# Two-layer transformer with cached attention and a seven-product blocked MLP

A Trainium2 kernel in Tile, and a series of changes to it. Each change is traced through the code, then its result is given.

The kernel runs two layers, each made of `attention`, `wo_phase`, `mlp_up` and `mlp_down`, over eight token tiles and one sample tile. The projections and the MLP split each fp32 operand into a high and a low F32R part, and TensorE forms three of the four cross products into PSUM. `mlp_up` walks 16 blocks of 256 hidden features, builds seven weight operands per block from four quadrants and their differences, and sends seven result tiles per block to DRAM through GpSimd DMAs. `mlp_down` reads them back, again with seven products. Pools are stacked from both sides of SBUF; Tile orders accesses and slot reuse, while `follow` and `behind` add explicit queue-order edges.

## The inputs

The reference program's inputs, by name, type and shape:

~~~text
x_prompt: float32 [1, 1024, 1024]
x_sample: float32 [8, 16, 1024]
cache_k_a: float32 [1, 8, 128, 4, 64]
cache_v_a: float32 [1, 8, 128, 4, 64]
cache_k_b: float32 [8, 128, 4, 64]
cache_v_b: float32 [8, 128, 4, 64]
g_attn: float32 [2, 1024]
g_mlp: float32 [2, 1024]
w_qkv_a: float32 [1, 1024, 1536]
g_q_a: float32 [1, 64]
g_k_a: float32 [1, 64]
sink_a: float32 [1, 16]
w_o_a: float32 [1, 1024, 1024]
g_kv: float32 [1024]
w_kv: float32 [1024, 512]
g_k_b: float32 [64]
w_q_b: float32 [1, 1024, 1024]
g_q_b: float32 [1, 64]
rel_bias_b: float32 [1, 16, 257]
w_o_b: float32 [1, 1024, 1024]
w_up: float32 [2, 1024, 4096]
w_down: float32 [2, 4096, 1024]
~~~

## The kernel

This version passes the check below. Parts that the changes do not touch are left out, as marked.

~~~python
from contextlib import ExitStack, nullcontext
import numpy as np
import concourse.bass as bass
import concourse.tile as tile
from concourse import mybir
F32 = mybir.dt.float32
F32R = mybir.dt.float32r
AF = mybir.ActivationFunctionType
ALU = mybir.AluOpType
AX = mybir.AxisListType
PE = mybir.EngineType.PE
P = 128
D = 1024
KC = D // P
NT = 8
ST = NT
NTILE = NT + 1
H = 16
KV = 4
G = 4
HD = 64
FF = 4096
FB = 256
NFB = FF // FB
SIDE = (0, 1, 6, 2, 3, 4, 5)
HB = 11
RORDER = (0, 1, 5, 2, 3, 6, 4)
EPS = 1e-6
BIG = 1e30
NREL = 257
SLOPES = [float(np.float32(2.0) ** np.float32(-8.0 * h / H)) for h in range(1, H + 1)]
C_BA = 0
C_SA = 256
C_SL2 = 544
C_SLS = 560
C_OH = 564
C_W = 568
def shape_constants():
# ... lines 39 to 47 left out
    for hh in range(4):
        for b in range(2):
            r = slice(b * 64 + hh * 16, b * 64 + hh * 16 + 16)
            sa[r, b * P : (b + 1) * P] = P + i[:, None] - np.arange(P)[None, :]
            sa[r, 256 + b * 16 : 256 + b * 16 + 16] = np.abs(i[:, None] - i[None, :])
# ... lines 53 to 58 left out
def halves(t):
    return [t[:, 0:4], t[:, 4:8]]
class Build:
    def __init__(self, tc, ins, outs):
        self.tc = tc
        self.nc = tc.nc
        self.ins = ins
        self.outs = outs
    def psum(self, role, shape, name):
        pool, tag = self.roles[role]
        return pool.tile(shape, F32, tag=tag, name=name)
    def psum_pools(self, st, name, banks, roles):
        pools = {}
        for tag, (bufs, _) in banks.items():
            pools[tag] = st.enter_context(
                self.tc.tile_pool(
                    name=f"ps_{name}_{tag}", bufs=bufs, space=bass.MemoryType.PSUM,
                    reuse_waits="tile",
                )
            )
        self.roles = {r: (pools[t], t) for r, t in roles.items()}
    def pool(self, st, name, bufs=1, side=None):
        return st.enter_context(
            self.tc.tile_pool(name=name, bufs=bufs, side=side, reuse_waits="tile")
        )
    def pad(self, st, name, n, side=None):
        self.pool(st, name, side=side).tile([P, n], F32, tag="pad", name="pad")
    def split(self, hi, lo, src, hi_eng="act", lo_eng="dve"):
        nc = self.nc
        if hi_eng == "act":
            a = nc.scalar.copy(hi, src)
        elif hi_eng == "pool":
            a = nc.gpsimd.tensor_copy(hi, src)
        else:
            a = nc.vector.tensor_copy(hi, src)
        e = nc.vector if lo_eng == "dve" else nc.gpsimd
        return a, e.tensor_tensor(lo, src, hi.bitcast(F32), ALU.subtract)
    def raw(self, shape):
        self.nraw += 1
        pool, tag = self.raws[self.nraw % len(self.raws)]
        return pool.tile(shape, F32, tag=tag, name=tag, bufs=2)
    def load_block(self, dst, w, n0, g, ks=range(0, KC, 2), first=False):
        nc = self.nc
        wr = w.rearrange("(k p) n -> p k n", p=P)
        for k0 in ks:
            raw = self.raw([P, 2, 512])
            step = 1 if first else 2
            for k in range(0, 2, step):
                self.gate = nc.sync.dma_start(
# ... lines 108 to 110 left out
    def load_wo(self, dst, w, half, ks):
        for k in ks:
            raw = self.raw([P, D])
            r0 = (half * 4 + k) * P
            self.nc.sync.dma_start(raw, w[r0 : r0 + P, :])
            self.split(dst[:, 0, k, :], dst[:, 1, k, :], raw, "pool" if "G" in self.engs else "act", lo_eng="pool" if "w" in self.engs else "dve")
    def eng(self, c):
        return self.nc.gpsimd if c in self.engs else self.nc.vector
    def wo_proj(self, ps, oh, ol, w, nn, ks=range(4)):
        nc = self.nc
        for k in ks:
            nc.tensor.matmul(ps, oh[:, k, :], w[:, 0, k, nn], start=(k == 0), stop=False)
            nc.tensor.matmul(ps, oh[:, k, :], w[:, 1, k, nn], start=False, stop=False)
            nc.tensor.matmul(ps, ol[:, k, :], w[:, 0, k, nn], start=False, stop=(k == 3))
    def split_g(self, hi, lo, raw, g, k0, first=False):
        nc = self.nc
        for k in range(raw.shape[1]):
# ... lines 128 to 135 left out
    def wslot(self, kc=KC, n=512):
        self.nw += 1
        return self.wa[(self.nw + 1) % 2].tile([P, 2, kc, n], F32R, tag="w", name="w")
    def stats(self, small, junk, x, t):
        nc = self.nc
        ssq = small.tile([P, 1], F32, tag="xssq", name="xssq")
        nc.scalar.activation(junk, x, AF.Square, accum_out=ssq)
        nc.vector.tensor_scalar(self.vx[:, t : t + 1], ssq, 1.0 / D, EPS, ALU.mult, ALU.add)
# ... lines 144 to 151 left out
    def proj(self, ps, ah, al, w, ks=range(KC)):
        nc = self.nc
        for k in ks:
            a, b = ah[k // 4][:, k % 4, :], al[k // 4][:, k % 4, :]
            nc.tensor.matmul(ps, a, w[:, 0, k, :], start=(k == 0), stop=False)
            nc.tensor.matmul(ps, a, w[:, 1, k, :], start=False, stop=False)
            nc.tensor.matmul(ps, b, w[:, 0, k, :], start=False, stop=(k == KC - 1))
    def q_stage1(self, work, small, ps, t, nb, fold):
# ... lines 160 to 162 left out
        qr = work.tile([P, 8, HD], F32, tag="qr", name="qr", bufs=self.qrb)
        nc.scalar.activation(qn, ps3, AF.Square)
        nc.scalar.copy(qr, ps3)
        ssq = small.tile([P, 8], F32, tag="qssq", name="qssq")
        nc.vector.tensor_reduce(ssq, qn, AX.X, ALU.add)
        ms = small.tile([P, 8], F32, tag="qms", name="qms")
# ... lines 169 to 174 left out
        rs = small.tile([P, 8], F32, tag="qrs", name="qrs")
# ... lines 176 to 178 left out
    def q_stage2(self, qpool, qr, t):
        pt = self.transpose_pairs(qr, 4)
        qT = qpool.tile([P, 2, G, P], F32R, tag="qT", name="qT", bufs=2)
# ... lines 182 to 191 left out
    def transpose_pairs(self, x, n):
        pt = self.psum("q", [P, n, P], "ps_q")
        xf = x.rearrange("p h d -> p (h d)")
        for i in range(n):
            self.nc.tensor.transpose(pt[:, i, :], xf[:, i * P : (i + 1) * P], self.ident)
        return pt
    def stack(self, src, even, odd):
        a, b = slice(0, 64), slice(64, 128)
        self.split(even[a], even[b], src[a])
        self.split(odd[b], odd[a], src[b])
    def kv_stage1(self, work, small, ps, t, gk, gq8, gkq8, vst, kout, vout):
        nc = self.nc
        ps3 = ps[:, 0:256].rearrange("p (h d) -> p h d", d=HD)
        kw = work.tile([P, 2, KV, HD], F32, tag="kw", name="kw")
# ... lines 206 to 217 left out
        ssq = small.tile([P, KV], F32, tag="kssq", name="kssq")
        nc.vector.tensor_reduce(ssq, kn, AX.X, ALU.add)
        ms = small.tile([P, KV], F32, tag="kms", name="kms")
        nc.vector.tensor_scalar(ms, ssq, self.ex[:, t : t + 1], 1.0 / HD, ALU.add, ALU.mult)
        rs = small.tile([P, KV], F32, tag="krs", name="krs")
# ... lines 223 to 230 left out
    def k_stack(self, work, kn, gq8):
        nc = self.nc
        ks = work.tile([P, KV, HD], F32, tag="ks", name="ks")
        nc.vector.tensor_tensor(ks, kn, gq8.unsqueeze(1).to_broadcast([P, KV, HD]), ALU.mult)
        return ks
# ... lines 236 to 249 left out
    def p_split(self, apool, get):
        nc = self.nc
        pt = self.psum("t", [P, G, P], "ps_tr")
        for i in range(G):
            nc.tensor.transpose(pt[:, i, :], get(i), self.ident)
        pth = apool.tile([P, G * P], F32R, tag="pth", name="pth")
        ptl = apool.tile([P, G * P], F32R, tag="ptl", name="ptl")
        self.split(pth, ptl, pt.rearrange("p h q -> p (h q)"))
        return pth, ptl
    def pv_mm(self, pv, v, pts, first, last):
        self.nc.tensor.matmul(pv, v, pts[0], start=first, stop=False)
        self.nc.tensor.matmul(pv, v, pts[1], start=False, stop=last)
# ... lines 262 to 269 left out
    def pv_store(self, apool, pv, dst, j):
        nc = self.nc
        t = apool.tile([P, 512], F32, tag="pvt", name="pvt", bufs=2)
# ... lines 273 to 278 left out
    def pv_out(self, apool, pv, oT, j):
        nc = self.nc
        t = apool.tile([64, 2, 2, P], F32, tag="pvt", name="pvt", bufs=1)
# ... lines 282 to 290 left out
    def score_a(self, apool, small, t, j, qT, probs):
        nc = self.nc
        t0 = max(0, t - 1)
        W = (t - t0 + 1) * P
        bias = self.cst[:, C_BA + 256 - W : C_BA + 256]
        mn = small.tile([P, G], F32, tag="mn", name="mn")
        l = small.tile([P, G], F32, tag="l", name="l")
        p = apool.tile([P, G, 256], F32, tag="p", name="p", bufs=self.pb)
# ... lines 299 to 325 left out
    def sink_norm(self, small, nm, sink, l, n):
        nc = self.nc
        sd = small.tile([P, G], F32, tag="sd", name="sd")[:, :n]
        nc.vector.tensor_tensor(sd, nm, sink, ALU.add)
        se = small.tile([P, G], F32, tag="se", name="se")[:, :n]
        nc.scalar.activation(se, sd, AF.Exp)
        nc.vector.tensor_tensor(l, l, se, ALU.add)
        li = small.tile([P, G], F32, tag="li", name="li")[:, :n]
        self.mark = nc.vector.reciprocal(li, l)
        return li
    def score_b(self, apool, small, t, j, qT, probs):
# ... lines 337 to 342 left out
        l = small.tile([P, G, 2], F32, tag="l", name="l")
        li = small.tile([P, G], F32, tag="li", name="li")
        def mm(out, i, sl, n):
            for v in range(2):
                nc.tensor.matmul(
                    out, qT[:, i, :], self.KT[:, sl : sl + n, j, v, :],
                    start=(v == 0), stop=(v == 1),
                )
        for i2 in range(0, G, 2):
# ... lines 352 to 363 left out
            mn = small.tile([P, 2, 2], F32, tag="mnb", name="mnb")
# ... lines 365 to 376 left out
            for i in range(2):
                h = i2 + i
                p = apool.tile([P, 640], F32, tag="p", name="p", bufs=self.pb)
# ... lines 380 to 399 left out
    def score_w(self, apool, small, t, j, qT, probs):
# ... lines 401 to 404 left out
        W = nk * P
        ps = []
        l = small.tile([P, G], F32, tag="l", name="l")
        li = small.tile([P, G], F32, tag="li", name="li")
        for i2 in range(0, G, 2):
# ... lines 410 to 416 left out
            mn = small.tile([P, 2, 2], F32, tag="mnb", name="mnb")
# ... lines 418 to 427 left out
            for i in range(2):
                h = i2 + i
                p = apool.tile([P, 640], F32, tag="p", name="p", bufs=self.pb)
# ... lines 431 to 443 left out
    def spill_sample(self, layer, nb, qTs):
        for j in range(2):
            self.nc.sync.dma_start(
                self.qT8d[layer][2 * nb + j], qTs[j].rearrange("p h q -> p (h q)").bitcast(F32)
            )
    def unit(self, up, small, layer, bp, j, v8, gq8, cache_k, cache_v):
        nc = self.nc
        kc = up.tile([P, 2, HD], F32, tag="kc", name="kc")
        nc.sync.dma_start(kc, cache_k[2 * bp : 2 * bp + 2, :, j, :].rearrange("b k d -> k b d"))
        vc = up.tile([P, 2, P], F32R, tag="vc", name="vc")
        vh, vl = vc[:, :, 0:HD], vc[:, :, HD:P]
        vr = up.tile([P, 2, HD], F32, tag="vr", name="vr")
        nc.sync.dma_start(vr, cache_v[2 * bp : 2 * bp + 2, :, j, :].rearrange("b k d -> k b d"))
        qu = up.tile([P, 2, P], F32R, tag="qu", name="qu")
# ... lines 458 to 461 left out
        kb = up.tile([P, 288], F32R, tag="kb", name="kb")
# ... lines 463 to 467 left out
        else:
            bias = up.tile([P, 288], F32, tag="ub", name="ub")
# ... lines 470 to 480 left out
        else:
            ks = up.tile([P, 2, P], F32R, tag="uks", name="uks")
# ... lines 483 to 495 left out
        mn = small.tile([P, 1], F32, tag="smn", name="smn")
        pn = up.tile([P, P], F32, tag="pn", name="pn")
        nc.gpsimd.memset(pn, 0.0)
        p = up.tile([P, 288], F32, tag="sp", name="sp") if layer == 0 else bias
        l = small.tile([P, 1], F32, tag="sl", name="sl")
# ... lines 501 to 507 left out
        else:
            nc.vector.tensor_tensor_reduce(s, s, bias, 1.0, BIG, ALU.add, ALU.min, mn)
            nc.scalar.activation(p, s, AF.Exp, bias=mn, scale=-1.0, accum_out=l)
            li = small.tile([P, 1], F32, tag="sli", name="sli")
# ... lines 512 to 520 left out
        pts = up.tile([P, 2, 2, P], F32R, tag="pts", name="pts")
# ... lines 522 to 533 left out
        t = up.tile([64, 2, P], F32, tag="uot", name="uot")
        nc.scalar.copy(t, po[64:P])
        nc.vector.tensor_tensor(t, po[0:64], t, ALU.add)
        so = up.tile([P, 2, 32], F32, tag="so", name="so")
# ... lines 538 to 544 left out
    def load_gvec(self, pool, g, tag, mul=None):
        t = pool.tile([P, HD], F32, tag=tag, name=tag)
        self.nc.sync.dma_start(t, g.partition_broadcast(P))
        if mul is not None:
            self.nc.vector.tensor_scalar(t, t, mul, None, ALU.mult)
        return t
    def x_in(self, t):
        return self.xp_in[t * P : (t + 1) * P, :] if t < NT else self.xs_in
    def norm(self, small, junk, x):
        nc = self.nc
        ssq = small.tile([P, 1], F32, tag="mssq", name="mssq")
        nc.scalar.activation(junk, x, AF.Square, accum_out=ssq)
        ms = small.tile([P, 1], F32, tag="mms", name="mms")
        nc.vector.tensor_scalar(ms, ssq, 1.0 / D, EPS, ALU.mult, ALU.add)
        rs = small.tile([P, 1], F32, tag="mrs", name="mrs")
        nc.gpsimd.tensor_tensor(rs, ms, self.mhalf[:, 0:1], ALU.pow)
        return nc.vector.scalar_tensor_tensor(x, x, rs, self.gb, ALU.mult, ALU.mult)
    def wo_phase(self, layer, sx, x8, wo):
        nc = self.nc
        with ExitStack() as st:
# ... lines 565 to 569 left out
            def O(t, z):
# ... lines 571 to 573 left out
                if len(xs) % 5 < 2:
                    xs[t] = self.rawp.tile([P, D], F32, tag="raw", name="x")
                else:
                    xs[t] = work.tile([P, D], F32, tag="x", name="x", bufs=3)
# ... lines 578 to 582 left out
            def second():
                self.last = work.tile([P, 4, P], F32, tag="o2", name="o2")
                return self.last
            def load_o(t, z):
                o = work.tile([P, 4, P], F32, tag=f"o{z}", name="o")
                self.load_halves(layer, 1, t, o, second, nc.vector)
                oh = work.tile([P, 4, P], F32R, tag=f"oh{z}", name="oh")
                ol = work.tile([P, 4, P], F32R, tag=f"ol{z}", name="ol")
                self.split(oh, ol, o)
                osp[t] = oh, ol
            def M(t):
# ... lines 594 to 601 left out
                if t not in self.kept:
                    self.norm(small, work.tile([P, D], mybir.dt.bfloat16, tag="junk", name="junk"), x)
            def turn(src, dst, c, d):
                ps = self.psum("n", [P, 4, P], "ps_n")
                for k in range(4):
                    nc.tensor.transpose(ps[:, k, :], src[:, k * P : (k + 1) * P], self.ident)
                self.split(dst[0][:, d, c], dst[1][:, d, c], ps)
            def S(i):
                x1, x2 = xs[i], xs[i + NT // 2]
                s = self.sums() if i else self.sums0
                tt = nc.gpsimd.tensor_tensor
                tt(s[0], x2[:, lo], x2[:, hi], ALU.add)
                tt(s[1], s[0], x1[:, lo], ALU.subtract)
                tt(s[2], x1[:, lo], x2[:, lo], ALU.subtract)
                tt(s[3], x1[:, hi], s[1], ALU.subtract)
                return [x1[:, lo], x1[:, hi], x2[:, hi], *s]
            def T(i, src):
                c = slice(i * P, i * P + P)
                for p in (0, 1, 2, 3, 4, 5, 6):
                    turn(src[p], sx[p], c, slice(0, 4))
            order = WO_ORDER[layer]
            ready, pend = set(), []
# ... lines 624 to 627 left out
            for n, t in enumerate(order):
# ... lines 629 to 636 left out
                if t == ST:
                    def sample():
                        for h in range(2):
                            turn(xs[ST][:, h * 512 : h * 512 + 512], x8, slice(0, P), slice(4 * h, 4 * h + 4))
                    pend.append(sample)
                elif (t + 4) % NT in ready:
                    i = t % 4
# ... lines 644 to 646 left out
    def combos(self, a11, a12, a21, a22, s):
        tt = self.nc.vector.tensor_tensor
        tt(s[0], a21, a22, ALU.add)
        tt(s[1], s[0], a11, ALU.subtract)
        tt(s[3], a12, s[1], ALU.subtract)
        tt(s[2], a11, a21, ALU.subtract)
    def mm3(self, ps, ah, al, bh, bl, first, last):
        mm = self.nc.tensor.matmul
        a = mm(ps, ah, bh, start=first, stop=False, skip_group_check=True)
        mm(ps, ah, bl, start=False, stop=False, skip_group_check=True)
        return a, mm(ps, al, bh, start=False, stop=last, skip_group_check=True)
    def behind(self, a, b):
        self.tc.add_manual_dep(b.ins, a.ins.name, AFTER, reason="order")
    def follow(self, a, b):
        if self.pe is not None:
            self.behind(self.pe, a)
        self.pe = b
    def up_pools(self, st, layer):
        sx = [None] * 8
        for p in (6, 2, 3, 5, 7, 4, 1, 0):
            pool = self.pool(st, f"h{p}_{layer}", side="right")
            shape = [P, KC, P] if p == 7 else [P, 4, NT // 2 * P]
            sx[p] = [pool.tile(shape, F32R, tag=f"sx{v}", name="sx") for v in range(2)]
        qp = self.pool(st, f"uq{layer}", side="right")
        rp = self.pool(st, f"ur{layer}", side="right")
        return sx[:7], sx[7], (qp, rp)
    def up_raw(self, layer, pools, b):
        rp = pools[1]
        wu = self.ins["w_up"][layer].rearrange("(h k p) n -> h p k n", h=2, p=P)
        raw = []
        for h in range(2):
            r = rp.tile([P, 4, FB], F32, tag="r", name="ru", bufs=3)
            self.nc.sync.dma_start(r, wu[h, :, :, b * FB : (b + 1) * FB])
            raw.append(r)
        return raw
    def mlp_up(self, layer, sx, x8, rp, raw0):
        nc = self.nc
        tt = nc.vector.tensor_tensor
        with ExitStack() as st:
            self.psum_pools(
# ... lines 687 to 689 left out
            groups = [[f"t0{n}" for n in (1, 2, 0, 3)] + ["q00", "q01"], ["t11", "t12"], ["t10", "t13"], ["q10", "q11"]]
            home = {}
            for n, tags in enumerate(groups):
                wp = self.pool(st, f"uw{n}_{layer}")
                home.update((t, wp) for t in tags)
            hp = self.pool(st, f"uh{layer}")
            def weights(b):
                raw = self.up_raw(layer, rp, b) if b else raw0
                quad = []
                for h in range(2):
                    q = [
                        take(f"q{b % 2}{v}") if h else rp[0].tile([P, 4, FB], F32R, tag=f"q{v}", name="wq")
                        for v in range(2)
                    ]
                    self.split(q[0], q[1], raw[h])
                    quad.append(q)
                b11, b12 = raw[0][:, :, 0:P], raw[0][:, :, P:FB]
                b21, b22 = raw[1][:, :, 0:P], raw[1][:, :, P:FB]
                t = b11, b22, b12, b21
                tt(t[0], b12, b11, ALU.subtract)
                tt(t[2], b22, b12, ALU.subtract)
                tt(t[1], b22, t[0], ALU.subtract)
                tt(t[3], b21, t[1], ALU.subtract)
                ts = [None] * 4
                for n in (1, 2, 0, 3):
                    w = take(f"t{b % 2}{n}")
                    self.split(w[:, 0], w[:, 1], t[n])
                    ts[n] = w[:, 0], w[:, 1]
                q = lambda h, n: [quad[h][v][:, :, n * P : n * P + P] for v in range(2)]
                return quad, [q(0, 0), q(1, 0), q(1, 1), ts[3], ts[0], ts[1], ts[2]]
            def act(t, src):
                a = nc.scalar.activation(t, src, AF.Relu)
                nc.scalar.activation(t, t, AF.Square)
                return a
            def sample(quad):
                s8 = self.psum("s", [P, FB], "ps_s8")
                z = []
                for h in range(2):
                    for k in range(4):
                        kk = h * 4 + k
                        z.append(self.mm3(
                            s8, x8[0][:, kk], x8[1][:, kk], quad[h][0][:, k], quad[h][1][:, k],
                            kk == 0, kk == KC - 1,
                        ))
                self.follow(z[0][0], z[-1][1])
                h8 = hp.tile([P, FB], F32, tag="h8", name="h8")
                self.marks = [act(h8, s8)]
                return h8
            def turn(b, h8):
                t8 = self.psum("t", [P, 2, P], "ps_t8")
                for h in range(2):
                    nc.tensor.transpose(t8[:, h], h8[:, h * P : h * P + P], self.ident)
                h8t = hp.tile([P, 2, 2, P], F32R, tag="h8t", name="h8t")
                self.split(h8t[:, 0], h8t[:, 1], t8)
                nc.gpsimd.dma_start(self.h8d[b], h8t.bitcast(F32))
            def tokens(blk, quad, ws, e, c, with_sample):
                w = c.stop - c.start
                v = [z[:, c] for z in e]
                def product(ps, p, first, last):
                    (wh, wl), (sh, sl) = ws[p], sx[SIDE[p]]
                    z = [
                        self.mm3(
                            ps, wh[:, k], wl[:, k], sh[:, k, c], sl[:, k, c],
                            first and k == 0, last and k == 3,
                        )
                        for k in range(4)
                    ]
                    self.follow(z[0][0], z[-1][1])
                X = self.psum("x", [P, 512], "ps_x")[:, 0:w]
                Y = self.psum("y", [P, 512], "ps_y")[:, 0:w]
                Z = self.psum("z", [P, 512], "ps_z")[:, 0:w]
                product(X, 0, True, True)
                nc.scalar.copy(v[0], X)
                product(Z, 1, True, True)
                tt(v[0], Z, v[0], ALU.add)
                act(v[0], v[0])
                product(X, 5, False, True)
                nc.scalar.copy(v[1], X)
                if with_sample:
                    h8 = sample(quad)
                product(X, 6, False, True)
                a = nc.scalar.copy(v[3], X)
                product(Y, 4, True, True)
                b = tt(v[3], Y, v[3], ALU.add)
                if with_sample:
                    self.marks += [a, b]
                act(v[3], v[3])
                product(X, 3, False, True)
                act(v[2], X)
                if with_sample:
                    turn(blk, h8)
                product(Y, 2, False, True)
                tt(v[1], Y, v[1], ALU.add)
                act(v[1], v[1])
            def wtile(tag):
                return home[tag].tile([P, 4, FB] if tag[0] == "q" else [P, 2, 4, P], F32R, tag=tag, name="w")
            new = {t: wtile(t) for tags in groups for t in tags}
            take = lambda tag: new.pop(tag) if tag in new else wtile(tag)
            self.pe = None
            for b in range(NFB):
                quad, ws = weights(b)
                e = [hp.tile([P, 512], F32, tag="h", name="hc", bufs=HB) for _ in range(4)]
                if b == 0:
                    tokens(b, quad, ws, e, slice(0, 256), False)
                    tokens(b, quad, ws, e, slice(256, 512), True)
                else:
                    tokens(b, quad, ws, e, slice(0, 512), True)
                s = [hp.tile([P, 512], F32, tag="h", name="hs", bufs=HB) for _ in range(3)]
                self.combos(*e, [s[0], s[1], e[2], s[2]])
                for p, z in enumerate((e[0], e[1], e[3], s[0], s[1], e[2], s[2])):
                    nc.gpsimd.dma_start(self.hd[b // 4][:, p, b % 4], z)
    def mlp_down(self, layer, out):
        nc = self.nc
        tt = nc.vector.tensor_tensor
        wd = self.ins["w_down"][layer].rearrange("(b h p) n -> h p b n", h=2, p=P)
        with ExitStack() as st:
# ... lines 806 to 811 left out
            def fresh(tag):
                shape, dt = kinds[tag[0]]
                return homes[tag].tile(shape, dt, tag=tag, name=tag)
            slots = {}
            def place(name, *tags, side=None):
                pool = self.pool(st, f"d{name}{layer}", side=side)
                for t in tags:
                    homes[t] = pool
                    slots[t] = fresh(t)
            def take(tag):
                return slots.pop(tag) if tag in slots else fresh(tag)
            for n, tags in enumerate((("p0",), ("w2",), ("s2",), ("r5", "r6"), ("h8",), ("s1",), ("w1",), ("s0",))):
                place(f"e{n}_", *tags, side="right")
            place("a", "w0", "r1")
            place("b", "r2")
            place("c", "r3")
            place("d", "r4")
            xp = self.pool(st, f"dx{layer}")
            xs = {}
            for t in range(NT // 2, NT):
                xs[t] = xp.tile([P, D], F32, tag=f"x{t}", name="x")
            self.bias_tiles(xp)
            xp.tile([P, 504], F32, tag="pad", name="pad")
            place("g", "r0")
            yp = self.pool(st, f"dy{layer}")
            for t in (ST, 0, 1):
                xs[t] = yp.tile([P, D], F32, tag=f"x{t}", name="x")
            yp = self.pool(st, f"dz{layer}")
            for t in (2, 3):
                xs[t] = yp.tile([P, D], F32, tag=f"x{t}", name="x")
            self.pe = self.sp = None
            self.nr = 0
            def take_raw():
                self.nr += 1
                return take(f"r{RORDER[(self.nr - 1) % 7]}")
            N = [slice(0, 512), slice(512, 1024)]
            ns = NFB // 4
            count = 0
            for s in range(ns):
                b = [[None, None], [None, None]]
                svs = {}
                def load(dst, src):
                    a = nc.sync.dma_start(dst, src)
                    if s == 0:
                        if self.sp is not None:
                            self.behind(self.sp, a)
                        self.sp = a
                def load_b(h, n):
                    r = take_raw()
                    load(r, wd[h, :, s * 4 : s * 4 + 4, N[n]])
                    b[h][n] = r
                def load_s(p):
                    nonlocal count
                    z = take(f"s{count % 3}")
                    svs[p] = z, f"w{(count + (count >= 9) + (count >= 16)) % 3}"
                    count += 1
                    load(z[:, 1].bitcast(F32), self.hd[s][:, p])
                def wsplit(p, src):
                    w = take(svs[p][1])
                    self.cut = self.split(w[:, 0], w[:, 1], src)
                    return w[:, 0], w[:, 1]
                def ssplit(p):
                    z = svs[p][0]
                    self.cut = self.split(z[:, 0], z[:, 1], z[:, 1].bitcast(F32))
                    return z[:, 0], z[:, 1]
                def load_x(*ts):
                    for t in ts if s == 0 else ():
                        load(xs[t], self.xd[t])
                if layer == 0 and s == 1:
                    self.prep_bias(self.dp)
                def load_h():
                    h8 = take("h8")
                    for q in range(4):
                        load(h8[:, q].bitcast(F32), self.h8d[s * 4 + q])
                    return h8
                def early(n):
                    return self.tc.high_priority(n) if s == 0 else nullcontext()
# ... lines 889 to 902 left out
                load_x(*range(NT // 2, NT))
                def product(banks, w, sv, first, done):
                    for i in range(4):
                        c = slice(i * P, i * P + P)
# ... lines 907 to 914 left out
                        done(i)
                def sample(ps, w, h, first, last):
                    z = [
                        self.mm3(
# ... lines 919 to 924 left out
                def add(t, n, ps):
                    tt(xs[t][:, N[n]], ps, xs[t][:, N[n]], ALU.add)
                def store(t):
                    if s == ns - 1:
                        nc.sync.dma_start(out(t), xs[t])
                bank = lambda role: self.psum(role, [P, 512], f"ps_{role}")
                X = [bank("x") for _ in range(4)]
# ... lines 932 to 948 left out
                Z = [bank("y") for _ in range(4)]
# ... lines 950 to 963 left out
                Y = [bank("y") for _ in range(4)]
# ... lines 965 to 970 left out
                def third(i):
                    add(i, 1, Y[i])
                    store(i)
# ... lines 974 to 988 left out
                def fourth(i):
                    add(i + 4, 0, X[i])
                    store(i + 4)
                product(X, w, sv, False, fourth)
    def bias_tiles(self, pool):
        self.tb = pool.tile([H, NREL], F32, tag="tb", name="tb")
        self.fr = pool.tile([H, 384], F32, tag="fr", name="fr")
        self.big = pool.tile([P, KV, 288], F32, tag="big", name="big")
    def prep_bias(self, dp):
        nc = self.nc
        with ExitStack() as st:
# ... lines 1000 to 1005 left out
            fd = dp.tile([H, 384], F32, tag="fd", name="fd")
            nc.sync.dma_start(fd, fr)
            rd = dp.tile([H, P, 384], F32, tag="rd", name="rd")
            nc.sync.dma_start(rd, fd[0:H].unsqueeze(1).to_broadcast([H, P, 384]))
            ra = rd[0:H]
            def fsrc(h, off, n, nh, hs, w):
                return bass.AP(
                    tensor=ra.tensor, offset=ra.offset + h * P * 384 + 127 + off,
                    ap=[[383, n], [hs * P * 384, nh], [1, w]],
                )
# ... lines 1016 to 1023 left out
            self.biasSd = dp.tile([KV, P, 288], F32, tag="biasSd", name="biasSd")
            nc.sync.dma_start(self.biasSd[0:KV].rearrange("j p c -> p j c"), big)
    def load_gains(self, pool):
        nc, I = self.nc, self.ins
        g = pool.tile([5 * KC, P], F32, tag="pvt", name="g", bufs=1)
# ... lines 1029 to 1033 left out
    def turn_gains(self, g):
        nc = self.nc
        ps = self.psum("m", [P, 5 * KC], "ps_g")
        nc.tensor.transpose(ps, g, self.ident[0 : 5 * KC, 0 : 5 * KC])
        nc.vector.tensor_copy(self.gcol, ps)
    def token_scales(self, t, need_r):
# ... lines 1040 to 1043 left out
        if need_r:
            nc.gpsimd.tensor_tensor(
                self.rx[:, t : t + 1], self.vx[:, t : t + 1], self.mhalf[:, 0:1], ALU.pow
            )
    def run(self):
        nc, tc = self.nc, self.tc
        I = self.ins
# ... lines 1051 to 1057 left out
        with ExitStack() as top:
            cp = self.pool(top, "const")
            self.pad(top, "edge", 104, "right")
            dp = top.enter_context(tc.tile_pool(name="dram", bufs=1, space=bass.MemoryType.DRAM))
            self.dp = dp
            def const(shape, name):
                return cp.tile(shape, F32, tag=name, name=name)
            eye = cp.tile([P, P], F32, tag="eye", name="eye")
            nc.sync.dma_start(eye, I["eye"])
            self.identr = cp.tile([P, P], F32R, tag="identr", name="identr")
# ... lines 1068 to 1076 left out
            def dram(shape, name):
                return dp.tile(shape, F32, tag=name, name=name)
            self.oTd = [
                [
                    [dram([P, 2 if t < NT and CFG[l]["o2"] else 1, 4, P], f"oTd{l}_{b}_{t}")
                     for t in range(NTILE)]
                    for b in range(2)
# ... lines 1084 to 1087 left out
            self.hTd = [dram([P, 2, KC, P], f"hTd{t}") for t in range(NTILE)]
            self.hd = [dram([P, 7, 4, 512], f"hd{n}") for n in range(NFB // 4)]
            self.h8d = [dram([P, 2, 2, P], f"h8d{n}") for n in range(NFB)]
            self.qT8d = [[dram([P, 512], f"qT8d{l}_{j}") for j in range(KV)] for l in range(2)]
            self.o2 = [c["o2"] for c in CFG]
# ... lines 1093 to 1101 left out
            for layer in range(2):
                with ExitStack() as st:
                    low = st.enter_context(ExitStack())
                    self.rawp = self.pool(low, f"raw{layer}", 2)
                    self.wa = [self.pool(low, f"wa{layer}")]
                    self.nw = 0
                    keep = self.pool(low, f"keep{layer}")
                    self.gb = keep.tile([P, D], F32, tag="gb", name="gb")
                    self.sums = lambda: [
                        keep.tile([P, 512], F32, tag=f"s{n}", name="s") for n in range(4)
# ... lines 1112 to 1114 left out
                    with ExitStack() as more:
                        self.wa.append(self.pool(more, f"wb{layer}"))
                        wo = self.attention(layer)
                    sx, x8, rp = self.up_pools(st, layer)
                    raw0 = self.up_raw(layer, rp, 0)
                    self.wo_phase(layer, sx, x8, wo)
                    low.close()
                    self.mlp_up(layer, sx, x8, rp, raw0)
                self.mlp_down(layer, y if layer else lambda t: self.xd[t])
    def sinks(self, ring):
        nc, I = self.nc, self.ins
        self.cst = ring.tile([P, C_W], F32, tag="cst", name="cst")
        nc.sync.dma_start(self.cst, I["consts"])
        self.sink = ring.tile([P, H], F32, tag="sink", name="sink")
        nc.sync.dma_start(self.sink, I["sink_a"][0].partition_broadcast(P))
        self.nsink = ring.tile([P, H], F32, tag="nsink", name="nsink")
        nc.vector.tensor_scalar(self.nsink, self.sink, -1.0, None, ALU.mult)
        self.ssink = ring.tile([P, KV], F32, tag="ssink", name="ssink")
        for i in range(G):
            oh, sv = self.cst[:, C_OH + i : C_OH + i + 1], self.sink[:, i : H : G]
            if i == 0:
                nc.vector.tensor_scalar(self.ssink, sv, oh, None, ALU.mult)
            else:
                nc.vector.scalar_tensor_tensor(self.ssink, sv, oh, self.ssink, ALU.mult, ALU.add)
        self.snsink = ring.tile([P, KV], F32, tag="snsink", name="snsink")
        nc.vector.tensor_scalar(self.snsink, self.ssink, -1.0, None, ALU.mult)
    def attention(self, layer):
        nc, I = self.nc, self.ins
        A = layer == 0
# ... lines 1144 to 1158 left out
        with ExitStack() as st:
# ... lines 1160 to 1171 left out
            self.scratch = lambda s, d, n: work.tile(s, d, tag="scr", name=n, bufs=2)
# ... lines 1173 to 1175 left out
            self.nraw = 1
            self.raws = [(self.rawp, "raw")]
            if cfg["rx"]:
                self.raws += [(ring, "raw2")]
            self.qrb = cfg["qrb"]
            self.KT = kvp.tile([P, NT, KV, 2, P], F32R, tag="KT", name="KT")
            self.VS = kvp.tile([P, NT, KV, P], F32R, tag="VS", name="VS")
            v8 = kvp.tile([P, KV, P], F32R, tag="v8", name="v8")
            hts, qTs, qss, kss, probs, oTs, xr = {}, {}, {}, {}, {}, {}, {}
            x_src = self.x_in if A else lambda t: self.xd[t]
            def X(t):
                if A and t == ST:
                    xr[t] = apool.tile([P, D], F32, tag="qT", name="x", bufs=2)
                elif A:
                    xr[t] = work.tile([P, D], F32, tag="x", name="x", bufs=2)
                elif t == ST:
                    nb = cfg["bias_bufs"]
                    x = ring.tile([P, G, 256], F32, tag="biasB", name="x", bufs=nb)
                    xr[t] = x.rearrange("p g k -> p (g k)")
                else:
                    xr[t] = self.rawp.tile([P, D], F32, tag="raw", name="x")
                nc.sync.dma_start(xr[t], x_src(t))
            def N(t, at="h"):
                x = xr.pop(t)
                if at == "h":
                    hh = hpool.tile([P, 2, 4, P], F32R, tag="hh", name="hh")
                    hl = hpool.tile([P, 2, 4, P], F32R, tag="hl", name="hl")
                    hh, hl = ([z[:, 0], z[:, 1]] for z in (hh, hl))
                elif at == "p" and A:
                    hh = apool.tile([P, 2, 4, P], F32R, tag="p", name="hh", bufs=cfg["p_bufs"])
                    hl = apool.tile([P, 2, 4, P], F32R, tag="p", name="hl", bufs=cfg["p_bufs"])
                    hh, hl = ([z[:, 0], z[:, 1]] for z in (hh, hl))
                elif at == "pt":
                    hh = [apool.tile([P, 4, P], F32R, tag="pth", name="hh") for _ in range(2)]
                    hl = [apool.tile([P, 4, P], F32R, tag="ptl", name="hl") for _ in range(2)]
                else:
                    n = cfg["p_bufs"]
                    hh = [apool.tile([P, 4, P], F32R, tag="p", name="hh", bufs=n) for _ in range(2)]
                    hl = [apool.tile([P, 4, P], F32R, tag="p", name="hl", bufs=n) for _ in range(2)]
# ... lines 1215 to 1220 left out
            def spill(t):
                for z in range(2):
                    c = slice(4 * z, 4 * z + 4)
                    for v in range(2):
                        d = nc.sync.dma_start(self.hTd[t][:, v, c], hts[t][v][z].bitcast(F32))
                        if t in (0, 1, ST):
                            self.behind(self.gate, d)
            def R(t):
                hh = hpool.tile([P, 2, 4, P], F32R, tag="hh", name="hh")
                hl = hpool.tile([P, 2, 4, P], F32R, tag="hl", name="hl")
                for z, tl in enumerate((hh, hl)):
                    src = self.hTd[t][:, z].rearrange("p (a k) q -> p a k q", a=2)
                    nc.sync.dma_start(tl.bitcast(F32), src)
                hts[t] = [hh[:, 0], hh[:, 1]], [hl[:, 0], hl[:, 1]]
            def chunks(t, w, done, role):
                ps = []
                def chunk(k):
                    if k == 0:
                        ps.append(self.psum(role, [P, 512], "ps_mm"))
                    self.proj(ps[0], *hts[t], w(), [k])
                    if k == KC - 1:
                        done(ps[0])
                return [lambda k=k: chunk(k) for k in range(KC)]
            def K1(t, role="m"):
                def done(ps):
                    ko, vo = self.kv_out[layer].get(t, (None, None))
                    vst = self.VS[:, t] if t < NT else v8
                    kss[t] = self.kv_stage1(work, small, ps, t, gk, gq8, gkq8, vst, ko, vo)
                return chunks(t, lambda: wkv, done, role)
            def K2(t):
                if t < NT:
                    self.k_transpose(kss.pop(t), [self.KT[:, t, :, v] for v in range(2)])
                else:
                    kt8 = self.rawp.tile([P, KV, P], F32R, tag="raw", name="kt8")
                    self.k_transpose(kss.pop(t), [kt8])
                    nc.sync.dma_start(self.kT8d[layer], kt8.bitcast(F32))
            def Q1(t, nb, role="m"):
                def done(ps):
                    qss[t] = self.q_stage1(work, small, ps, t, nb, A)
                return chunks(t, lambda: wq[nb], done, role)
            def Q2(t, nb):
                r = self.q_stage2(apool, qss.pop(t), t)
                if t == ST:
                    self.spill_sample(layer, nb, r)
                else:
                    qTs[t, 2 * nb], qTs[t, 2 * nb + 1] = r
# ... lines 1267 to 1286 left out
            def O(g, pv):
# ... lines 1288 to 1291 left out
                if j % 2 == 0:
                    oTs[t] = work.tile([P, 4, P], F32, tag="oT", name="oT")
# ... lines 1294 to 1302 left out
                def fill(i):
                    i, m = (i - 1, n) if n >= cfg["lead"] else (i, n + 1)
                    for f in fills[max(0, len(fills) * i // m) : max(0, len(fills) * (i + 1) // m)]:
                        f()
# ... lines 1307 to 1323 left out
            def U(n):
                j, bp = n // 4, n % 4
                return self.unit(up, small, layer, bp, j, v8, gq8, ck, cv)
            def second():
                self.last = self.scratch([P, 4, P], F32, "o2")
                return self.last
            def WO(t, half):
# ... lines 1331 to 1333 left out
                if kind == 0:
                    oh = work.tile([P, 4, P], F32R, tag="ks", name="oh")
                    ol = work.tile([P, 4, P], F32R, tag="kw", name="ol")
                elif kind == 1:
                    oh = work.tile([P, 4, P], F32R, tag="qr", name="oh", bufs=self.qrb)
                    ol = work.tile([P, 4, P], F32R, tag="qr", name="ol", bufs=self.qrb)
                else:
                    oh = hpool.tile([P, 4, P], F32R, tag="hh", name="oh")
                    ol = hpool.tile([P, 4, P], F32R, tag="hl", name="ol")
                self.split(oh, ol, o, "pool" if "O" in self.engs else "act", "pool" if "o" in self.engs else "dve")
                home = cfg["xt"].get(("AB"[half], t))
                if home == "x":
                    xt = work.tile([P, D], F32, tag="x", name="xo", bufs=2)
                elif home in ("hh", "hl"):
                    xt = hpool.tile([P, D], F32, tag=home, name="xo")
                else:
                    xt = self.rawp.tile([P, D], F32, tag="raw", name="xo")
# ... lines 1351 to 1366 left out
            def bias_b(j):
                b = ring.tile([P, G, 256], F32, tag="biasB", name="biasB", bufs=cfg["bias_bufs"])
                nc.sync.dma_start(b, self.fsrc(j * G, 0, P, G, 1, 256))
                nc.vector.memset(b[0:64, :, 192:256], BIG)
                self.biasB[j] = b
# ... lines 1372 to 1408 left out
            gkq8 = ring.tile([P, HD], F32, tag="gkq", name="gkq")
# ... lines 1410 to 1419 left out
            def run(fs):
                for f in fs:
                    f()
            def weave(*fs):
                for z in zip(*fs):
                    run(z)
# ... lines 1426 to 1466 left out
            def prefetch(g):
                for c, t in plan.get(g, ()):
                    if c in "AB":
                        pre[c, t] = WO(t, "AB".index(c))
# ... lines 1471 to 1479 left out
            def NX(t):
                N(t)
                if t + 1 < NT:
                    X(t + 1)
            def loads(g):
                for n, at in enumerate(cfg["ld"]):
                    for i in range(4):
                        if at[i] == g:
                            load(n, i)
# ... lines 1489 to 1563 left out
TAIL = [
# ... lines 1565 to 1582 left out
WO_PRIO = 600
AFTER = mybir.DependencyInfo(mybir.DependencyClass.NoSync, mybir.DependencyReason.DATA)
EARLY = (300, 150, 110, 90)
WO_ORDER = [[0, 4, 1, 5, 2, 6, 3, 7, ST], [0, 4, 1, 5, 6, 2, 7, 3, ST]]
CFG = [
# ... lines 1588 to 1592 left out
TC_KW = dict(schedule_with_timeline_sim=True)
_INS = [
# ... lines 1595 to 1598 left out
_OUTS = [
# ... lines 1600 to 1610 left out
def kernel(**inputs):
# ... lines 1612 to 1618 left out
    for name, a in given.items():
        arrays[f"in_{name}"] = a
        ins[name] = nc.dram_tensor(
# ... lines 1622 to 1624 left out
    for i, (shape, dtype) in enumerate(_OUTS):
        dt = mybir.dt.from_np(np.dtype(dtype))
        outs.append(nc.dram_tensor(f"out_{i}", shape, dt, kind="ExternalOutput").ap())
# ... lines 1628 to 1632 left out
~~~

## The check

Each version is built for the chip and then run in the instruction-level simulator with its race detector on. The run must end, and the outputs must be finite and agree with the reference within bounds. A version can fail by a data race (a PSUM bank conflict among them), a semaphore race, a deadlock, NaN or inf, wrong values, a read of memory that it has not written, or a refusal by the build. The simulator fills memory that was never written with NaN and refuses most reads of bytes that still belong to an earlier tile. Tile gives a tile its slot at its first write; tiles of one tag take their slots in the order in which the code first writes them, while other ready work may be reordered; a deadlock over slots is found when the kernel is built.

## Change 1, to the kernel above

This one passes the check and is taken as given; some later changes start from it.

~~~diff
--- before.py
+++ after.py
@@ -24,6 +24,7 @@
 NFB = FF // FB
 SIDE = (0, 1, 6, 2, 3, 4, 5)
 HB = 11
+EARLY_BLOCKS = 2
 RORDER = (0, 1, 5, 2, 3, 6, 4)
 EPS = 1e-6
 BIG = 1e30
@@ -693,12 +694,13 @@
                 wp = self.pool(st, f"uw{n}_{layer}")
                 home.update((t, wp) for t in tags)
             hp = self.pool(st, f"uh{layer}")
+            qe = self.pool(st, f"ue{layer}", side="right")
             def weights(b):
                 raw = self.up_raw(layer, rp, b) if b else raw0
                 quad = []
                 for h in range(2):
                     q = [
-                        take(f"q{b % 2}{v}") if h else rp[0].tile([P, 4, FB], F32R, tag=f"q{v}", name="wq")
+                        take(f"q{b % 2}{v}") if h else (qe if b == 1 else rp[0]).tile([P, 4, FB], F32R, tag=f"q{v}", name="wq")
                         for v in range(2)
                     ]
                     self.split(q[0], q[1], raw[h])
~~~

## Change 2, on top of change 1

~~~diff
--- before.py
+++ after.py
@@ -680,7 +680,21 @@
             self.nc.sync.dma_start(r, wu[h, :, :, b * FB : (b + 1) * FB])
             raw.append(r)
         return raw
-    def mlp_up(self, layer, sx, x8, rp, raw0):
+    def up_first(self, layer, pools):
+        tt = self.nc.gpsimd.tensor_tensor
+        raw = self.up_raw(layer, pools, 0)
+        q = [pools[0].tile([P, 4, FB], F32R, tag=f"q{v}", name="wq") for v in range(2)]
+        self.split(q[0], q[1], raw[0], "act", "pool")
+        both = pools[1].tile([P, 4, FB], F32, tag="r", name="rt", bufs=3)
+        b11, b12 = raw[0][:, :, 0:P], raw[0][:, :, P:FB]
+        b21, b22 = raw[1][:, :, 0:P], raw[1][:, :, P:FB]
+        t = b11, both[:, :, 0:P], b12, both[:, :, P:FB]
+        tt(t[0], b12, b11, ALU.subtract)
+        tt(t[1], b22, t[0], ALU.subtract)
+        tt(t[3], b21, t[1], ALU.subtract)
+        tt(t[2], b22, b12, ALU.subtract)
+        return raw, q, t
+    def mlp_up(self, layer, sx, x8, rp, first):
         nc = self.nc
         tt = nc.vector.tensor_tensor
         with ExitStack() as st:
@@ -696,14 +710,18 @@
             hp = self.pool(st, f"uh{layer}")
             qe = self.pool(st, f"ue{layer}", side="right")
             def weights(b):
-                raw = self.up_raw(layer, rp, b) if b else raw0
+                raw, q0, t0 = first if b == 0 else (self.up_raw(layer, rp, b), None, None)
+                lo = "dve" if b else "pool"
                 quad = []
                 for h in range(2):
+                    if h == 0 and b == 0:
+                        quad.append(q0)
+                        continue
                     q = [
                         take(f"q{b % 2}{v}") if h else (qe if b == 1 else rp[0]).tile([P, 4, FB], F32R, tag=f"q{v}", name="wq")
                         for v in range(2)
                     ]
-                    self.split(q[0], q[1], raw[h])
+                    self.split(q[0], q[1], raw[h], lo_eng=lo)
                     quad.append(q)
                 b11, b12 = raw[0][:, :, 0:P], raw[0][:, :, P:FB]
                 b21, b22 = raw[1][:, :, 0:P], raw[1][:, :, P:FB]
@@ -715,7 +733,7 @@
                 ts = [None] * 4
                 for n in (1, 2, 0, 3):
                     w = take(f"t{b % 2}{n}")
-                    self.split(w[:, 0], w[:, 1], t[n])
+                    self.split(w[:, 0], w[:, 1], t[n], lo_eng=lo)
                     ts[n] = w[:, 0], w[:, 1]
                 q = lambda h, n: [quad[h][v][:, :, n * P : n * P + P] for v in range(2)]
                 return quad, [q(0, 0), q(1, 0), q(1, 1), ts[3], ts[0], ts[1], ts[2]]
@@ -788,18 +806,28 @@
             new = {t: wtile(t) for tags in groups for t in tags}
             take = lambda tag: new.pop(tag) if tag in new else wtile(tag)
             self.pe = None
-            for b in range(NFB):
-                quad, ws = weights(b)
-                e = [hp.tile([P, 512], F32, tag="h", name="hc", bufs=HB) for _ in range(4)]
-                if b == 0:
-                    tokens(b, quad, ws, e, slice(0, 256), False)
-                    tokens(b, quad, ws, e, slice(256, 512), True)
-                else:
-                    tokens(b, quad, ws, e, slice(0, 512), True)
-                s = [hp.tile([P, 512], F32, tag="h", name="hs", bufs=HB) for _ in range(3)]
+            halves = [slice(0, 256), slice(256, 512)]
+            def htile(name):
+                return hp.tile([P, 512], F32, tag="h", name=name, bufs=HB)
+            def finish(b, e):
+                s = [htile("hs") for _ in range(3)]
                 self.combos(*e, [s[0], s[1], e[2], s[2]])
                 for p, z in enumerate((e[0], e[1], e[3], s[0], s[1], e[2], s[2])):
                     nc.gpsimd.dma_start(self.hd[b // 4][:, p, b % 4], z)
+            begun = []
+            for b in range(EARLY_BLOCKS):
+                quad, ws = weights(b)
+                e = [htile("hc") for _ in range(4)]
+                tokens(b, quad, ws, e, halves[0], False)
+                begun.append((b, quad, ws, e))
+            for b, quad, ws, e in begun:
+                tokens(b, quad, ws, e, halves[1], True)
+                finish(b, e)
+            for b in range(EARLY_BLOCKS, NFB):
+                quad, ws = weights(b)
+                e = [htile("hc") for _ in range(4)]
+                tokens(b, quad, ws, e, slice(0, 512), True)
+                finish(b, e)
     def mlp_down(self, layer, out):
         nc = self.nc
         tt = nc.vector.tensor_tensor
@@ -1118,10 +1146,10 @@
                         self.wa.append(self.pool(more, f"wb{layer}"))
                         wo = self.attention(layer)
                     sx, x8, rp = self.up_pools(st, layer)
-                    raw0 = self.up_raw(layer, rp, 0)
+                    first = self.up_first(layer, rp)
                     self.wo_phase(layer, sx, x8, wo)
                     low.close()
-                    self.mlp_up(layer, sx, x8, rp, raw0)
+                    self.mlp_up(layer, sx, x8, rp, first)
                 self.mlp_down(layer, y if layer else lambda t: self.xd[t])
     def sinks(self, ring):
         nc, I = self.nc, self.ins
~~~

The change adds `up_first`, which prepares part of block 0's weights on GpSimd before `wo_phase`, and runs the first token halves of two blocks before their second halves. Two things are to be checked: whether the `HB` slots of tag `h` cover both open blocks, and whether the `t` that `weights(0)` splits holds each difference of the original `w_up` values.

`EARLY_BLOCKS` is 2, so the first loop takes 8 `hc` tiles of tag `h`. `finish(0, e)` takes 3 more, which makes 11, and `HB` is 11. The three `hs` tiles of `finish(1, e)` wait for slots of block 0, freed by its `combos` and its seven GpSimd stores. Those need only block 0's two halves, so the slots suffice.

Call the original quadrants A, B, C, E for `b11`, `b12`, `b21`, `b22`. `up_first` writes in place: the halves of `raw[0]` become B−A and E−B, and the other two differences go to `both`. `weights(0)` unpacks these as `t0` but never reads `t0`. It rebinds `t = b11, b22, b12, b21` and runs the four subtractions again on the changed `raw[0]`.

`t[0]` becomes (E−B)−(B−A) where B−A is needed. `t[2]` becomes E−(E−B) = B instead of E−B, `t[1]` 2B−A instead of E−B+A, and `t[3]` C−2B+A instead of C−E+B−A. They feed products 4, 6, 5 and 3, so `v[1]`, `v[2]` and `v[3]` of block 0 are wrong in both layers and reach `hd`.

Verdict: it gives wrong values.

Result: the version gave wrong values.

~~~text
output 0 (1, 1024, 1024): relative error 9.194e-01 (under 2e-2 is asked for); farthest at (0, 389, 969): 9.3115873336792 for -1.8046995401382446
output 1 (8, 16, 1024): relative error 2.068e-06 (under 2e-2 is asked for); farthest at (7, 1, 784): 1.7067606449127197 for 1.7067852020263672
output 2 (1, 1, 128, 4, 64): relative error 4.467e-07 (under 2e-2 is asked for); farthest at (0, 0, 58, 1, 12): -2.8925559520721436 for -2.892559051513672
output 3 (1, 1, 128, 4, 64): relative error 4.934e-07 (under 2e-2 is asked for); farthest at (0, 0, 102, 1, 16): 3.4338486194610596 for 3.4338455200195312
output 4 (1, 512, 4, 64): relative error 6.033e-01 (under 2e-2 is asked for); farthest at (0, 110, 1, 13): -3.1988484859466553 for -0.027339715510606766
[cut]
~~~

## Change 3, to the kernel above

~~~diff
--- before.py
+++ after.py
@@ -687,7 +687,7 @@
                 st, f"up{layer}", dict(x=(2, 1), z=(2, 1), y=(2, 1), s=(1, 1), t=(1, 1)),
                 dict(x="x", y="y", z="z", s="s", t="t"),
             )
-            groups = [[f"t0{n}" for n in (1, 2, 0, 3)] + ["q00", "q01"], ["t11", "t12"], ["t10", "t13"], ["q10", "q11"]]
+            groups = [["t10", "t13"], [f"t0{n}" for n in (1, 2, 0, 3)] + ["q00", "q01"], ["t11", "t12"], ["q10", "q11"]]
             home = {}
             for n, tags in enumerate(groups):
                 wp = self.pool(st, f"uw{n}_{layer}")
@@ -822,9 +822,9 @@
                 return slots.pop(tag) if tag in slots else fresh(tag)
             for n, tags in enumerate((("p0",), ("w2",), ("s2",), ("r5", "r6"), ("h8",), ("s1",), ("w1",), ("s0",))):
                 place(f"e{n}_", *tags, side="right")
+            place("c", "r3")
             place("a", "w0", "r1")
             place("b", "r2")
-            place("c", "r3")
             place("d", "r4")
             xp = self.pool(st, f"dx{layer}")
             xs = {}
~~~

The change moves the pool for `t10` and `t13` to the front of `groups` in `mlp_up`, and places `r3` before `w0`, `r1` and `r2` in `mlp_down`. Two things are to be checked: whether each moved weight tile's first write waits only on earlier tiles that can be released without it, and whether the ordered first loads in `mlp_down` can all get their bytes.

Each `t` or `q` tile takes 4 KiB. Counted from the end of `const`, `t10` and `t13` now lie at 0–8 KiB of the left stack, `t00` to `t03` with `q00` and `q01` at 8–32, `t11` and `t12` at 32–40; `q10`, `q11` and `uh` stay put. Under them lay `low`'s pools, beginning with `raw` and `wa`. `low.close()` precedes `mlp_up`, and the readers of those tiles belong to `attention` and `wo_phase`. Neither can read a weight made inside `mlp_up`, so every moved first write waits on work that finishes without it.

In `mlp_down`, `r3` is loaded as 4 × 512 floats, 8 KiB, and starts at 0: exactly `t10` and `t13`. `w0`, `r1` and `r2` shift up 8 KiB, the same distance as the `t0`, `q0`, `t11` and `t12` tiles beneath them. `r4` and all later pools keep their offsets, since the sum is unchanged. So each first write waits on the same weight tiles as in the kernel that builds: `r3` on products 4 and 3 of block 15, `r2` on products 5 and 6. No first load gains a new wait.

Verdict: it passes the check.

Result: the version passed the check.

## Change 4, on top of change 1

~~~diff
--- before.py
+++ after.py
@@ -788,18 +788,28 @@
             new = {t: wtile(t) for tags in groups for t in tags}
             take = lambda tag: new.pop(tag) if tag in new else wtile(tag)
             self.pe = None
-            for b in range(NFB):
-                quad, ws = weights(b)
-                e = [hp.tile([P, 512], F32, tag="h", name="hc", bufs=HB) for _ in range(4)]
-                if b == 0:
-                    tokens(b, quad, ws, e, slice(0, 256), False)
-                    tokens(b, quad, ws, e, slice(256, 512), True)
-                else:
-                    tokens(b, quad, ws, e, slice(0, 512), True)
-                s = [hp.tile([P, 512], F32, tag="h", name="hs", bufs=HB) for _ in range(3)]
+            halves = [slice(0, 256), slice(256, 512)]
+            def htile(name):
+                return hp.tile([P, 512], F32, tag="h", name=name, bufs=HB)
+            def finish(b, e):
+                s = [htile("hs") for _ in range(3)]
                 self.combos(*e, [s[0], s[1], e[2], s[2]])
                 for p, z in enumerate((e[0], e[1], e[3], s[0], s[1], e[2], s[2])):
                     nc.gpsimd.dma_start(self.hd[b // 4][:, p, b % 4], z)
+            begun = []
+            for b in range(EARLY_BLOCKS):
+                quad, ws = weights(b)
+                e = [htile("hc") for _ in range(4)]
+                tokens(b, quad, ws, e, halves[0], False)
+                begun.append((b, quad, ws, e))
+            for b, quad, ws, e in begun:
+                tokens(b, quad, ws, e, halves[1], True)
+                finish(b, e)
+            for b in range(EARLY_BLOCKS, NFB):
+                quad, ws = weights(b)
+                e = [htile("hc") for _ in range(4)]
+                tokens(b, quad, ws, e, slice(0, 512), True)
+                finish(b, e)
     def mlp_down(self, layer, out):
         nc = self.nc
         tt = nc.vector.tensor_tensor
~~~

The change runs the first token half of blocks 0 and 1 before the second half of either, and leaves later blocks whole. Two things are to be checked: whether the `HB` slots of tag `h` cover both blocks' `e` tiles and the `s` tiles of `finish`, and whether both blocks' weight tiles keep separate storage until their second halves have read them.

The first loop calls `htile("hc")` four times for each of two blocks, which holds 8 slots of tag `h`. `finish(0, e)` adds three `hs` tiles: 11, equal to `HB`. The three tiles of `finish(1, e)` take slots of block 0, freed once `combos` and the seven GpSimd stores have read them. Those depend on block 0's two halves only, and `tokens(b, quad, ws, e, halves[1], True)` for block 1 writes tiles already held. Block 2's four tiles take block 0's other four slots, 7 + 4 = 11. The slots cover every step.

Block 0 keeps its weights in `t00` to `t03`, `q00`, `q01` and the `uq` pair; block 1 uses `t10` to `t13`, `q10`, `q11` and the `qe` pair. No slot is shared, so `weights(1)` overwrites none of block 0's split weights. Its `r` loads need only block 0's weight subtractions and splits to finish, no product. The first rewrite of block 0's tiles is in `weights(2)` and of block 1's in `weights(3)`; each waits for products and a `sample` that `follow` puts before block 2. Both sets survive their second halves.

Verdict: it passes the check.

Result: the version passed the check.
